# A change to a kernel

A Trainium2 kernel in raw Bass. Each change is traced through the code before it is run; then its result is given, and at the end why.

## The inputs

From the reference program:

~~~python
D_MODEL = 1024
BATCH = 1
SEQ = 256
DEPTH = 2
GRID_W = 64
CTX_LEN = 256
EPS = 1e-6
NEG_INF = -1e30
D_A = 1024
K_A = 3
N_HEADS = 8
N_KV = 2
HEAD_DIM = 128
GROUP = N_HEADS // N_KV
Q_W = N_HEADS * HEAD_DIM
KV_W = N_KV * HEAD_DIM
WINDOW = 128
BLOCK = 128
ROPE_THETA = 10000.0
D_C = 1024
K_C = 4
LRU_BLOCKS = 8
LRU_BS = D_C // LRU_BLOCKS
LRU_C = 8.0
D_D = 1024
K_D = 31
N_BRANCH = 4
D_FF = -(-8 * D_MODEL // (3 * 256)) * 256
SPLIT_SIZES = (D_A, D_A, D_A, Q_W, KV_W, KV_W, D_C, D_C, D_D, D_D, N_BRANCH * D_MODEL)
N_IN = 3 * D_A + Q_W + 2 * KV_W + 2 * D_C + 2 * D_D + N_BRANCH * D_MODEL
kernel_name = 'hybrid_parallel_dit_block'
_drawn_inputs = setup_inputs
def setup_inputs(seed: int = 0) -> dict:
    key = jax.random.key(seed)
    ks = iter(jax.random.split(key, 40))
    f32 = jnp.float32
    def nrm(shape, scale):
        return jax.random.normal(next(ks), shape, f32) * scale
    u = jax.random.uniform(next(ks), (DEPTH, 2, D_C), f32, 0.9, 0.999)
    s = u ** (1.0 / LRU_C)
    lam = jnp.log(s) - jnp.log1p(-s)
    return {
        'x': nrm((BATCH, SEQ, D_MODEL), 1.0),
        'c': nrm((BATCH, D_MODEL), 1.0),
        'ctx': nrm((BATCH, CTX_LEN, D_MODEL), 1.0),
        'c_ctx': nrm((D_MODEL,), 1.0),
        'w_mod': nrm((DEPTH, D_MODEL, 6 * D_MODEL), 0.5 * D_MODEL ** -0.5),
        'b_mod': nrm((DEPTH, 6 * D_MODEL), 0.02),
        'g_mix': 1.0 + nrm((DEPTH, D_MODEL), 0.02),
        'w_in': nrm((DEPTH, D_MODEL, N_IN), D_MODEL ** -0.5),
        'conv_a': nrm((DEPTH, K_A, D_A), K_A ** -0.5),
        'sink': nrm((DEPTH, N_HEADS), 0.5),
        'conv_c': nrm((DEPTH, K_C, D_C), K_C ** -0.5),
        'conv_c_b': nrm((DEPTH, D_C), 0.02),
        'lru_wa': nrm((DEPTH, 2, LRU_BLOCKS, LRU_BS, LRU_BS), LRU_BS ** -0.5),
        'lru_ba': nrm((DEPTH, 2, D_C), 0.02),
        'lru_wx': nrm((DEPTH, 2, LRU_BLOCKS, LRU_BS, LRU_BS), LRU_BS ** -0.5),
        'lru_bx': nrm((DEPTH, 2, D_C), 0.02),
        'lru_lam': lam,
        'conv_d': nrm((DEPTH, K_D, D_D), K_D ** -0.5),
        'conv_d_b': nrm((DEPTH, D_D), 0.02),
        'ln_d_g': 1.0 + nrm((DEPTH, D_D), 0.02),
        'ln_d_b': nrm((DEPTH, D_D), 0.02),
        'w_a_out': nrm((DEPTH, D_A, D_MODEL), D_A ** -0.5),
        'w_b_out': nrm((DEPTH, Q_W, D_MODEL), Q_W ** -0.5),
        'w_c_out': nrm((DEPTH, D_C, D_MODEL), D_C ** -0.5),
        'w_d_out': nrm((DEPTH, D_D, D_MODEL), D_D ** -0.5),
        'w_out': nrm((DEPTH, D_MODEL, D_MODEL), D_MODEL ** -0.5),
        'g_ffn': 1.0 + nrm((DEPTH, D_MODEL), 0.02),
        'w_ffn_in': nrm((DEPTH, D_MODEL, 2 * D_FF), D_MODEL ** -0.5),
        'w_ffn_out': nrm((DEPTH, D_FF, D_MODEL), D_FF ** -0.5),
        'g_final': 1.0 + nrm((D_MODEL,), 0.02),
    }
def setup_inputs(seed=0):
    import zlib
    import numpy as np
    out = dict(_drawn_inputs(seed))
    spreads = {}
    factors = {'g_mix': 3.714,
     'sink': 8.0,
     'lru_ba': 48.656,
     'lru_bx': 37.798,
     'conv_d_b': 38.489,
     'ln_d_g': 64.0,
     'ln_d_b': 64.0,
     'g_ffn': 7.502,
     'g_final': 8.419,
     'conv_c_b': 3.563}
    for name, (base, spread) in spreads.items():
        noise = np.random.default_rng([zlib.crc32(name.encode()), seed]).standard_normal(out[name].shape)
        drawn = base * np.exp(spread * noise) if base else spread * noise
        out[name] = jnp.asarray(drawn.astype(out[name].dtype))
    for name, factor in factors.items():
        out[name] = (out[name] * factor).astype(out[name].dtype)
    return out
~~~

## The kernel

This version passes the check below. Parts that the changes do not touch are left out, as marked.

~~~python
from contextlib import ExitStack
import numpy as np
import concourse.bass as bass
from concourse import mybir
P = 128
F32 = mybir.dt.float32
F32R = mybir.dt.float32r
ALU = mybir.AluOpType
ACT = mybir.ActivationFunctionType
AX = mybir.AxisListType
ds = bass.ds
DEPTH = 2
D = 1024
KC = D // P
NX = 256
NC = 256
NT = NX + NC
HEADS, KVH, HD = 8, 2, 128
SCALE = float(HD) ** -0.5
EPS = 1e-6
TAPS_A, TAPS_C, TAPS_D = 3, 4, 31
# ... lines 22 to 47 left out
POOL_WHOLE = ("c_in", "kv", "q", "d_in", "c_out", "b_out", "a_cu", "a_b", "a_out", "w_out")
# ... lines 49 to 58 left out
NPRM = _at
# ... lines 60 to 63 left out
LAYER_SLABS = sum(n for _, n in STAGES)
def pair_base(layer, stage):
    n = layer * LAYER_SLABS
    for name, k in STAGES:
        if name == stage:
# ... lines 69 to 75 stand in the diff
        self.sem = sem
        self.names = names.split()
        self.base = base
    def at(self, n, name):
        return n * len(self.names) + (self.base + self.names.index(name) + 1)
def build(nc, stream, modw, lruw, xT, cT, prm, rope, consts, outT):
    with ExitStack() as ctx:
        def sb(name, n, dt=F32):
            return ctx.enter_context(nc.sbuf_tensor(name, [P, n], dt))
        def sem(name):
            return ctx.enter_context(nc.semaphore(name))
        X = sb("X", KC * NT)
        HH = sb("HH", KC * NT, F32R)
        HL = sb("HL", KC * NT, F32R)
        ZH = sb("ZH", KC * NT, F32R)
        ZL = sb("ZL", KC * NT, F32R)
        S = sb("S", KC * NT)
        G = sb("G", KC * GW)
        CD = sb("CD", KC * NT)
        PADA = sb("PADA", 2 * GW)
# ... lines 96 to 98 left out
        TMP = sb("TMP", 7 * NT)
        PRM = sb("PRM", DEPTH * NPRM)
        ROPE = sb("ROPE", 2 * NX)
        CST = sb("CST", 5 * P + 2)
        MOD = sb("MOD", 2 * 48)
        AMP = sb("AMP", 2 * 2 * KC)
# ... lines 105 to 111 stand in the diff
        BD2 = sb("BD2", KC)
        SM = sb("SM", 3 * 14)
        PS = ctx.enter_context(nc.psum_tensor("PS", [P, 8, 512], F32))
        HB = LT[:, 32:64]
        EPSC, EPS4 = EPST[:, 0:1], EPST[:, 1:2]
        IDENT, ONES, ROT = CST[:, 0:P], CST[:, P:2 * P], CST[:, 2 * P:3 * P]
        TRI = [CST[:, 3 * P:4 * P], CST[:, 4 * P:5 * P]]
        SEL = CST[:, 5 * P:5 * P + 2]
        COS, SIN = ROPE[:, 0:NX], ROPE[:, NX:2 * NX]
        def tmp(i, a=0, b=NT):
            return TMP[:, i * NT + a:i * NT + b]
# ... lines 123 to 125 left out
        PR = [tmp(4), PADA[:, 0:NT]]
# ... lines 127 to 130 left out
        KR = [CD[:, 4 * NT:5 * NT], CD[:, 5 * NT:6 * NT]]
        QR = [[S[:, (6 + t) * NT + s * NX:(6 + t) * NT + s * NX + NX] for t in range(2)] for s in range(2)]
        def lru(n, j, w=NT):
            if n == KC - 1 and j in (0, 2):
                return row(CD, KC - 2 + j // 2, w)
            return (ALT[j] if n % 2 else S[:, j * NT:(j + 1) * NT])[:, 0:w]
        def ctx_first(ap):
            return ap.rearrange("p (c t) -> p c t", c=2)[:, ::-1]
        def par(l, name, i=0, n=1):
            return PRM[:, ds(i + (l * NPRM + _cols[name]), n)] if not isinstance(i, int) else \
                PRM[:, l * NPRM + _cols[name] + i:l * NPRM + _cols[name] + i + n]
        def row(t, j, w=NT, a=0):
            return t[:, j * NT + a:j * NT + a + w] if isinstance(j, int) else t[:, ds(j * NT + a, w)]
        def lc(j, n, d):
            return LC[:, ds(n + (16 * j + 8 * d), 1)]
        def hb(n):
            return HB[:, n:n + 1]
        def bank(b, w=NT, a=0):
            return PS[:, b, a:a + w]
        def seqs(ap, c):
            return ap.rearrange("p (c t) -> p c t", c=c)
# ... lines 152 to 157 left out
        SQUARES = [PADA[:, 0:NT], PADA[:, NT:2 * NT]]
# ... lines 159 to 161 left out
        tile_done = [sem(f"tile_done{s}") for s in range(2)]
# ... lines 163 to 167 left out
        in_loaded, par_loaded, lru_loaded = sem("in_loaded"), sem("par_loaded"), sem("lru_loaded")
        x_loaded, rope_loaded = [sem(f"x_loaded{j}") for j in range(2)], sem("rope_loaded")
# ... lines 170 to 173 left out
        def stage_sems(l):
            a = {}
            def st(name, names=""):
                a[name] = Steps(sem(f"{name}_{l}"), names)
# ... lines 178 to 184 stand in the diff
                for eng in "apvhs":
# ... lines 186 to 192 stand in the diff
            st("ci_h", "zh")
            st("ci_l", "zl")
            st("ci_p", "gates")
            st("ac_a", "c" if l else "c zh")
            st("ac_v", "c0 c1 c2" if l else "g c0 c1 c2")
# ... lines 198 to 221 left out
            tiles = range(KC)
# ... lines 223 to 255 left out
        def _(sp):
            def load(n, s):
                sp.dma_start(RAW[:, s * SLAB:(s + 1) * SLAB], slab_of(stream, n)).then_inc(raw_loaded[s], 16)
            def load_mod(n, s):
                sp.dma_start(CD[:, s * SLAB:(s + 1) * SLAB], slab_of(modw, n)).then_inc(mod_loaded[s], 16)
# ... lines 261 to 275 stand in the diff
            for l in range(DEPTH):
                for s in range(2):
                    sp.wait_ge(mod_used[s], MOD_FIRST // 2 if l == 0 else (l + 1) * NMOD // 2)
                sp.dma_start(CD[:, :], lruw[l]).then_inc(lru_loaded, 16)
                def loads(first, end, mods=0, use=0):
                    cuts = [pair_base(l, name) - 1 for name in ("d_in", "c_out", "b_out")]
# ... lines 282 to 334 left out
        def _(pe):
            def mm(out, lhs, rhs, start, stop):
                return nc.tensor.matmul(out, lhs, rhs, start=start, stop=stop)
# ... lines 338 to 355 left out
            def slab(m, s, ops, nk=KC, before=None, mods=(), ready=None, order=(0, 1), halves=2, columns_free=None):
                begin(m, s, halves)
                if ready is not None:
                    for k in range(nk):
                        pe.wait_ge(ready[0], (k + 1) * ready[1])
                        if k == KC // 2 and halves == 1:
                            second_half(m, s)
                        for t, (z, w) in enumerate(ops):
                            last = products(s, t, z, w, k, nk)
                            if k == nk - 1:
                                last.then_inc(tile_done[s], 1)
                    for j in range(2):
                        for slot, u in mods:
                            (mod_products, mod_columns)[j](slot, u)
                    return
                for j, t in enumerate(order):
                    z, w = ops[t]
                    for k in range(nk):
                        if before is not None and z is Z and (t == 0 or ops[0][0] is not Z):
                            before(k)
                        if j == 0 and k == KC // 2 and halves == 1:
                            second_half(m, s)
                        last = products(s, t, z, w, k, nk)
                    last.then_inc(tile_done[s], 1)
                    if j == 1 and columns_free is not None:
                        pe.wait_ge(*columns_free)
                    for slot, u in mods:
                        (mod_products, mod_columns)[j](slot, u)
# ... lines 384 to 419 left out
            H, Z = (HH, HL), (ZH, ZL)
# ... lines 421 to 443 left out
            pe.wait_ge(L[0]["n1_s"].sem, KC - 1)
# ... lines 445 to 469 left out
            for l in range(DEPTH):
# ... lines 471 to 480 left out
                        pe.wait_ge(a["ci_a"].sem, a["ci_a"].at(n - 1, "i1"))
# ... lines 482 to 490 left out
                def rotate(st_a, st_p, n, s):
                    for t in range(2):
                        if f"c{t}" in st_a.names:
# ... lines 494 to 500 stand in the diff
                begin(b, 1)
                for c in range(NT // P):
                    out = PS[:, 2 + c // 2, (c % 2) * 2 * P:(c % 2 + 1) * 2 * P]
                    for k in range(KC):
                        w0 = SLAB + k * 2 * P
                        h0 = k * NT + c * P
                        mm(out, HH[:, h0:h0 + P], WH[:, w0:w0 + 2 * P], k == 0, False)
                        mm(out, HH[:, h0:h0 + P], WL[:, w0:w0 + 2 * P], False, False)
                        last = mm(out, HL[:, h0:h0 + P], WH[:, w0:w0 + 2 * P], False, k == KC - 1)
                    if c % 2:
# ... lines 511 to 526 stand in the diff
                    if u == 0:
                        pe.wait_ge(a["di_qs"].sem, n + 1)
                    if u < 2:
                        last = mm(bank(4 + u), QS[s][u], KT[kv], True, True)
                    else:
                        for q in range(2):
                            last = mm(bank(6, NC, q * NC), QS[s][2 + q],
                                      KT[kv][:, NX:NT], True, True)
                    last.then_inc(a["di_s"].sem, 1)
                def turn(n, u):
# ... lines 537 to 540 left out
                def weigh(n, u, kv):
                    pe.wait_ge(da.sem, da.at(n, f"t{u}"))
                    if u < 2:
                        for q in range(4):
                            last = mm(bank(7, P, u * P), VT[kv][q], PT[u][:, q * P:(q + 1) * P], q == 0, q == 3)
                    else:
                        for q in range(2):
                            for r in range(2):
# ... lines 549 to 563 stand in the diff
                    for x, steps in parts + [("", 2 * KC)]:
                        for done in range(done, steps):
                            t, k = divmod(done, KC)
                            if done == KC // 2:
                                second_half(b + n // 2, s)
                            last = products(s, t, H, W, k)
# ... lines 570 to 579 stand in the diff
                stage(l, "c_out", [(H, W), (Z, W)], before=lambda k: pe.wait_ge(a["ci_l"].sem, k + 1), pairs=(0, 3))
                b = pair_base(l, "c_out") + 3
                for s in range(2):
                    slab(b, s, [(H, W), (Z, W)], order=(1, 0) if s else (0, 1), halves=1)
                stage(l, "b_out", [(H, W), (Z, W)], before=lambda k: pe.wait_ge(a["bz_l"].sem, a["bz_l"].at(k, "z")))
                stage(l, "a_cu", [(H, W), (H, W)])
# ... lines 586 to 619 left out
        def _(act):
            def fn(out, in_, f, **kw):
                return nc.scalar.activation(out, in_, f, **kw)
            def high(m, s):
                act.wait_ge(raw_loaded[s], 16 * m + 16)
                for h in range(2):
                    x = slice(s * SLAB + h * HALF, s * SLAB + (h + 1) * HALF)
                    fn(WH[:, x], RAW[:, x], ACT.Copy).then_inc(hi_done[s], 1)
            def tiles(m, s, t=1):
                act.wait_ge(tile_done[s], 2 * m + (t + 1))
            warmed = [0]
            def table(f):
                if warmed[0]:
                    act.wait_ge(table_set, warmed[0])
                fn(WARM[:, :], EPSC, f).then_inc(table_set, 1)
                warmed[0] += 1
# ... lines 636 to 691 left out
            def norm_high(l, nm, shift, c_all, some=None):
                na, nv = L[l][nm + "_a"].sem, L[l][nm + "_v"].sem
                for k in some or range(KC):
                    for c in range(c_all):
                        act.wait_ge(nv, 1 + k * c_all + c + 1)
                        fn(row(HH, k, NX, c * NX), row(S, k, NX, c * NX) if some else bank(2 + 2 * (k % 2) + c, NX), ACT.Identity,
                           bias=MOD[:, c * 48 + shift + k:c * 48 + shift + k + 1]).then_inc(na, 1)
            def decay(l):
                if l > 0:
                    act.wait_ge(L[l - 1]["lam_v"].sem, len(L[l - 1]["lam_v"].names))
                ls = L[l]["lam_a"].sem
                fn(LT[:, 0:16], par(l, "lam", 0, 16), ACT.Abs).then_inc(ls, 1)
                act.wait_ge(ls, 1)
# ... lines 705 to 710 stand in the diff
                    act.wait_ge(L[0]["n1_s"].sem, k - 2)
# ... lines 712 to 725 stand in the diff
                C = seqs_of(l)
                W = C * NX
                if l > 0:
                    norm_root(l, "n1", 2)
                    high(pair_base(l, "c_in"), 1)
# ... lines 731 to 733 left out
                av, aa = a["ci_v"], a["ci_a"]
# ... lines 735 to 737 left out
                def front(n):
                    s, m = n % 2, b + n // 2
                    act.wait_ge(tile_done[s], 2 * m + 1)
                    fn(padded(n, 2), seqs(bank(2 * s), 2), ACT.Copy).then_inc(fa.sem, 1)
                    tiles(m, s)
                    act.wait_ge(slab_out[1 - s], m + (1 + s))
# ... lines 744 to 751 stand in the diff
                    fn(seqs(tmp(4, 0, W), C), padded(n, C), ACT.Tanh, scale=GELU_C * GELU_A).then_inc(fa.sem, 1)
                def decays(n):
# ... lines 754 to 756 left out
                    for j, name in enumerate(("r", "i")):
                        for d in range(2):
                            out = lru(n, 2 * d + j)
                            fn(seqs(out, 2) if d else ctx_first(out), seqs(bank(4 + 2 * d + j), 2), ACT.Tanh, scale=0.5,
# ... lines 761 to 772 stand in the diff
                for n in range(KC):
                    s, m = n % 2, b + n // 2
# ... lines 775 to 777 left out
                    high(m + 1, s)
# ... lines 779 to 799 left out
                act.wait_ge(ks.sem, ks.at(0, "c0"))
# ... lines 801 to 807 left out
                def q_in(n, s, m):
                    qs = a["q_a"].sem
                    for t in range(2):
                        fn(QR[s][t], bank(2 * s + t, NX), ACT.Copy).then_inc(qs, 1)
                    if l == 0:
                        for t in range(2):
                            fn(row(CD, 2 * n + t, NC, NX), bank(2 * s + t, NC, NX), ACT.Copy).then_inc(qs, 1)
# ... lines 815 to 857 stand in the diff
                    if l > 0:
                        tiles(m, s)
                        high(m + 1, s)
                    act.wait_ge(dp.sem, dp.at(n, f"o{units - 1}"))
                    act.wait_ge(a["di_qs"].sem, n + 1)
                    fn(row(CD, n, W), bank(7, W), ACT.Copy).then_inc(da.sem, 1)
                    tiles(m, s)
                    fn(padded(n, C), seqs(bank(2 * s + 1, W), C), ACT.Tanh, scale=0.5).then_inc(da.sem, 1)
# ... lines 866 to 874 stand in the diff
                stage(l, "c_out", gate("co"), some=(0, 3))
                b = pair_base(l, "c_out") + 3
                tiles(b, 0)
                high(b + 1, 0)
                gate("co")(KC - 2, 0, b)
                act.wait_ge(tile_done[1], 2 * b + 1)
# ... lines 881 to 887 left out
                def a_cu(n, s, m):
                    sa, sv = a["ac_a"], a["ac_v"]
# ... lines 890 to 892 left out
                    act.wait_ge(sv.sem, sv.at(n, "c2"))
# ... lines 894 to 970 left out
        def _(dve):
            V = nc.vector
            def tt(out, x, y, op):
                return V.tensor_tensor(out, x, y, op)
            def stt(out, x, sc, y, op0, op1):
                return V.scalar_tensor_tensor(out, x, sc, y, op0, op1)
            def ts(out, x, s1, s2, op0, op1=None):
                return V.tensor_scalar(out, x, s1, s2, op0, op1) if op1 is not None else V.tensor_scalar(out, x, s1, None, op0)
            MUL, ADD, SUB, MAX = ALU.mult, ALU.add, ALU.subtract, ALU.max
# ... lines 980 to 999 left out
            def decay_rates(l):
                la, lv = L[l]["lam_a"], L[l]["lam_v"]
                k0, y, pos, z, z2 = (LT[:, 0:16], LT[:, 16:32], LT[:, 32:48], LT[:, 48:64], LT[:, 64:80])
# ... lines 1003 to 1005 left out
                dve.wait_ge(lv.sem, lv.at(0, "den"))
                V.reciprocal(z, k0).then_inc(lv.sem, 1)
                dve.wait_ge(lv.sem, lv.at(0, "inv"))
# ... lines 1009 to 1011 left out
                dve.wait_ge(lv.sem, lv.at(0, "z2"))
                ts(k0, z2, 1.0 / 15, None, MUL).then_inc(lv.sem, 1)
                for j in range(6, 0, -1):
                    dve.wait_ge(lv.sem, lv.at(0, f"p{j}"))
                    stt(k0, k0, 1.0 / (2 * j + 1), z2, ADD, MUL).then_inc(lv.sem, 1)
                dve.wait_ge(lv.sem, lv.at(0, "p0"))
                stt(k0, k0, 1.0, z, ADD, MUL).then_inc(lv.sem, 1)
# ... lines 1019 to 1025 stand in the diff
            V.memset(EPSC, EPS).then_inc(eps_set, 1)
            V.memset(EPS4, 4 * EPS).then_inc(eps_set, 1)
            V.memset(SILC[:, :], 0.0).then_inc(eps_set, 1)
            dve.wait_ge(eps_set, 3)
# ... lines 1030 to 1035 stand in the diff
                W = C * NX
                mv = a["mod_v"]
                def modulation(lo, hi, cols, names, which, g, off):
                    dve.wait_ge(mod_cols, cols)
                    for c in range(2):
                        tt(MOD[:, c * 48 + lo:c * 48 + hi], PS[:, 4, 0:96].rearrange("p (n c) -> p c n", c=2)[:, c, lo:hi],
                           par(l, "b_mod", lo, hi - lo), ADD).then_inc(mv.sem, 1)
                    dve.wait_ge(mv.sem, mv.at(0, names[0]))
                    for c in range(2 if names[1] else 0):
                        stt(AMP[:, (2 * which + c) * KC:(2 * which + c + 1) * KC],
# ... lines 1046 to 1059 stand in the diff
                    dve.wait_ge(na, KC + 1)
# ... lines 1061 to 1072 stand in the diff
                        for c in range(2):
                            tt(MOD[:, c * 48:c * 48 + 16].rearrange("p (h n) -> p h n", h=2)[:, :, 2 * p:2 * p + 2],
                               PS[:, 4, 0:32].rearrange("p (h n c) -> p c h n", h=2, c=2)[:, c, :, 2 * p:2 * p + 2],
                               par(l, "b_mod", 0, 16).rearrange("p (h n) -> p h n", h=2)[:, :, 2 * p:2 * p + 2], ADD).then_inc(mv.sem, 1)
# ... lines 1077 to 1123 left out
                def conv(out, src_at, n, c, name, taps, step, first_bias=None, some=None):
                    o = seqs(out, c)
                    for k in some or range(taps):
# ... lines 1127 to 1129 left out
                        elif k == 0:
                            ins = ts(o, src, w, None, MUL)
                        else:
                            ins = stt(o, src, w, o, MUL, ADD)
                        step(k, ins)
                av, aa = a["ci_v"], a["ci_a"]
                fa, fv = a["cf_a"], a["cf_v"]
                ar = a["ci_r"]
# ... lines 1138 to 1157 left out
                def gelu(n):
                    s = n % 2
                    dve.wait_ge(fa.sem, fa.at(n, "th"))
                    stt(padded(n, C), seqs(tmp(4, 0, W), C), 1.0, seqs(bank(2 * s + 1, W), C), ADD, MUL).then_inc(slab_out[s], 1)
                def weights(n):
                    for d in range(2):
# ... lines 1164 to 1180 stand in the diff
                def outputs(n):
                    dve.wait_ge(ar.sem, ar.at(n, "h1"))
                    tt(seqs(lru(n, 0, W), C), ctx_first(lru(n, 4))[:, 0:C], seqs(lru(n, 5, W), C), ADD).then_inc(ar.sem, 1)
                    dve.wait_ge(ar.sem, ar.at(n, "rec"))
                    dve.wait_ge(slab_out[n % 2], b + n // 2 + 2)
                    stt(seqs(lru(n, 5, W), C), seqs(lru(n, 0, W), C), 0.25, padded(n, C), MUL, MUL).then_inc(ar.sem, 1)
# ... lines 1187 to 1190 left out
                for n in range(KC):
                    front(n)
                    if n > 1:
                        scans(n - 2)
                    gelu(n)
                    if n > 1:
                        outputs(n - 2)
                    if n > 0:
# ... lines 1199 to 1210 stand in the diff
                        sa = a[which + "_a"]
                        dve.wait_ge(sa.sem, sa.at(n, "sg"))
                        if first:
                            tt(row(S, n, W), tmp(at + s, 0, W), bank(2 * s + 1, W), MUL).then_inc(slab_out[s], 1)
                        else:
                            sv = a[which + "_v"]
                            dve.wait_ge(slab_out[1 - s], m + (1 + s))
                            tt(bank(7, W), tmp(s, 0, W), bank(2 * s + 1, W), MUL).then_inc(sv.sem, 1)
                            dve.wait_ge(sv.sem, sv.at(n, "t"))
                            tt(row(S, n, W), row(S, n, W), bank(7, W), ADD).then_inc(slab_out[s], 1)
                    return body
                def cosines(sa, sv, n, s, out):
                    for t in range(2):
# ... lines 1224 to 1234 stand in the diff
                dve.wait_ge(av.sem, av.at(KC - 1, "iu1"))
                for t in range(2):
                    if t == 0:
                        dve.wait_ge(a["kv_a"].sem, a["kv_a"].at(0, "c0"))
                    else:
# ... lines 1240 to 1305 stand in the diff
                        for t in range(2):
                            j = 2 * i + t
                            acc = seqs(bank(4 + i % 2, W, t * W) if l else bank(4 + 2 * (i % 2) + t, W), C)
                            w = par(l, "conv_d", j + 8 * k)
                            out = seqs(row(CD, j, W), C) if k == TAPS_D - 1 else acc
                            if k > 0:
                                dve.wait_ge(sv, 2 * conv_order().index((i, k - 1)) + t + 1)
                            if k == 0:
                                ins = ts(out, padded(j, C, -(TAPS_D // 2)), w, BD2[:, j:j + 1], MUL, ADD)
                            else:
                                ins = stt(out, padded(j, C, k - TAPS_D // 2), w, acc, MUL, ADD)
# ... lines 1317 to 1503 left out
def slab_tiles(w, c0, c1=None, r0=0):
# ... lines 1505 to 1511 left out
    at = dict(zip(("a_b", "a_c", "a_u", "q", "k", "v", "r_g", "r_u", "d_v", "d_g", "gl"),
                  np.cumsum([0, D, D, D, D, 256, 256, D, D, D, D])))
# ... lines 1514 to 1542 left out
    inv = (10000.0 ** (-np.arange(0, half, 2, dtype=np.float32) / half)).astype(np.float32)
    tok = np.arange(NX)
    row_, col = (tok // 64).astype(np.float32), (tok % 64).astype(np.float32)
    ar, ac = row_[:, None] * inv, col[:, None] * inv
# ... lines 1547 to 1566 left out
    stream, modw, lruw, prm = [], [], [], []
# ... lines 1568 to 1580 left out
    rope, consts = constants()
# ... lines 1582 to 1591 left out
~~~

## The check

Each version is built for the chip and then run in the instruction-level simulator with its race detector on. The run must end, and the outputs must be finite and agree with the reference within bounds. A version can fail by a data race, a semaphore race, a deadlock, NaN or inf, wrong values, a read of memory that it has not written, or a refusal by the build. The simulator fills memory that was never written with NaN and refuses most reads of bytes that still belong to an earlier tile. The race detector takes semaphore waits and drains, with what follows from them, as order. Queue order serves between TensorE's matmuls and transposes, except in the row-tile case below; on another engine it does not order a compute instruction's write after an earlier compute instruction's read, whatever the distance. It also counts as data races, when nothing orders them, two engines on one PSUM bank and 32-partition quadrant, reads included; two matmuls from different row tiles of one tiling mode into one bank and quadrant; and two Pool instructions in which different Q7 cores both read or both write the same 16 partitions, the cores being counted from each operand's start partition. A wait on an engine's compute instruction covers its earlier compute instructions. Most reads of SBUF or PSUM bytes last written under another tensor's name are refused, padding included.

## Change 1, to the kernel above

~~~diff
--- before.py
+++ after.py
@@ -69,7 +69,7 @@
             return n // 2
         n += k
     raise KeyError(stage)
-ATTENTION = [[("t0", 6), ("t1", 9), ("o0", 9), ("t2", 13), ("o1", 13), ("n0", 14), ("o2", 16)],
+ATTENTION = [[("t0", 8), ("t1", 10), ("o0", 11), ("t2", 13), ("o1", 14), ("o2", 16)],
              [("t0", 12), ("t1", 14), ("o0", 16), ("o1", 16)]]
 class Steps:
     def __init__(self, sem, names, base=0):
@@ -105,7 +105,7 @@
         CIN = sb("CIN", 2 * KC)
         SILC = sb("SILC", 32 * KC)
         SG = sb("SG", 2 * KC)
-        LC = sb("LC", 3 * 16)
+        LC = sb("LC", 2 * 16)
         LT = sb("LT", 5 * 16)
         EPST = sb("EPST", 2)
         WARM = sb("WARM", 1)
@@ -178,7 +178,7 @@
             def both(name, names, turns):
                 a[name] = Steps(sem(name), names) if l == 0 else Steps(L[0][name].sem, names, turns * len(names.split()))
             st("lam_a", "abs exp")
-            st("lam_v", "pos den inv z z2 p6 p5 p4 p3 p2 p1 p0 log sp c0 c1 c2 hb")
+            st("lam_v", "pos den inv z z2 p6 p5 p4 p3 p2 p1 p0 log sp c0 c1 hb")
             first = " ".join(f"m0_{p} m1_{p} a0_{p} a1_{p}" for p in range(KC // 2)) + " pad" if l == 0 else "m0 m1 a0 a1"
             st("mod_v", f"b2 {first} m2 m3 m4 m5 a2 a3")
             for nm in ("n1", "n2"):
@@ -186,7 +186,7 @@
                     st(f"{nm}_{eng}")
             st("cf_a", "ru sq th")
             st("cf_v", "u0 u1 u2 u3 p")
-            st("ci_a", "r0 r1 i0 i1 t0 t1 a0 a1 e0 e1")
+            st("ci_a", "r0 r1 i0 i1 t0 t1 a0 a1")
             st("ci_s", "s0 s1")
             st("ci_v", "iu0 iu1 w0 w1")
             st("ci_r", "b0 b1 h0 h1 rec y")
@@ -261,15 +261,14 @@
             def slab_of(t, n):
                 return t[n] if isinstance(n, int) else t[ds(n, 1)]
             sp.dma_start(CIN[:, :], cT).then_inc(in_loaded, 16)
+            sp.dma_start(CST[:, :], consts).then_inc(par_loaded, 16)
+            sp.dma_start(PRM[:, :], prm).then_inc(par_loaded, 16)
             for j in range(2):
                 part = slice(j * KC // 2 * NT, (j + 1) * KC // 2 * NT)
                 sp.dma_start(X[:, part], xT[:, part]).then_inc(x_loaded[j], 16)
-            sp.dma_start(CST[:, :], consts).then_inc(par_loaded, 16)
-            sp.dma_start(PRM[:, :], prm).then_inc(par_loaded, 16)
+            load(0, 0)
             for j, n in enumerate(MOD_ORDER):
                 sp.dma_start(MOD_HOMES[j], slab_of(modw, n)).then_inc(first_loaded[j // 2], 16)
-                if j == 1:
-                    load(0, 0)
             sp.wait_ge(mod_used[0], 2)
             load(1, 1)
             sp.dma_start(ROPE[:, :], rope).then_inc(rope_loaded, 16)
@@ -494,7 +493,7 @@
                             pe.wait_ge(st_a.sem, st_a.at(n, f"c{t}"))
                         else:
                             out_of(pe, l, "kv", 0)
-                        mm(bank(4 + 2 * s + t, NX), ROT, KR[t][:, 0:NX] if st_a is a["kv_a"] else QR[s][t], True, True).then_inc(st_p.sem, 1)
+                        mm(bank(6 + s, NX, t * NX), ROT, KR[t][:, 0:NX] if st_a is a["kv_a"] else QR[s][t], True, True).then_inc(st_p.sem, 1)
                 b = pair_base(l, "kv")
                 slab(b, 0, [(H, NT), (H, NT)], halves=1)
                 gates(KC - 1)
@@ -511,16 +510,6 @@
                         last.then_inc(tile_done[1], 1)
                 pe.wait_ge(a["ci_a"].sem, a["ci_a"].at(KC - 1, "i1"))
                 rotate(a["kv_a"], a["kv_p"], 0, 0)
-                b = pair_base(l, "q")
-                slab(b, 0, [(H, W), (H, W)], halves=1)
-                for n in range(1, 4):
-                    slab(b + n // 2, n % 2, [(H, W), (H, W)], halves=1)
-                    if n == 1:
-                        pe.wait_ge(a["kv_v"].sem, a["kv_v"].at(0, "s1"))
-                    rotate(a["q_a"], a["q_p"], n - 1, (n - 1) % 2)
-                pe.wait_ge(a["q_v"].sem, a["q_v"].at(1, "s1"))
-                rotate(a["q_a"], a["q_p"], 3, 1)
-                b = pair_base(l, "d_in")
                 units = 3 if l == 0 else 2
                 dv, da, dp = a["di_v"], a["di_a"], a["di_p"]
                 def scores(n, u, kv, s):
@@ -549,15 +538,27 @@
                                 last = mm(bank(7, P, NX + q * P), VT[kv][2 + r],
                                           PT[0][:, (2 * q + r) * P:(2 * q + r + 1) * P], r == 0, r == 1)
                     last.then_inc(dp.sem, 1)
-                ahead = units == 3
+                b = pair_base(l, "q")
+                slab(b, 0, [(H, W), (H, W)], halves=1)
+                for n in range(1, 4):
+                    slab(b + n // 2, n % 2, [(H, W), (H, W)], halves=1)
+                    if n == 1:
+                        pe.wait_ge(a["kv_v"].sem, a["kv_v"].at(0, "s1"))
+                    if n == 3:
+                        for u in range(2):
+                            scores(0, u, 0, 0)
+                        pe.wait_ge(a["q_v"].sem, a["q_v"].at(0, "s1"))
+                    rotate(a["q_a"], a["q_p"], n - 1, (n - 1) % 2)
+                pe.wait_ge(a["q_v"].sem, a["q_v"].at(1, "s1"))
+                rotate(a["q_a"], a["q_p"], 3, 1)
+                b = pair_base(l, "d_in")
                 for n in range(HEADS):
                     kv, s = n // (HEADS // KVH), n % 2
-                    parts = [x for x in ATTENTION[l] if x[0] != "n0" or n + 1 < HEADS]
+                    parts = list(ATTENTION[l])
                     if n == 0:
-                        pe.wait_ge(a["q_v"].sem, a["q_v"].at(2, "s1"))
                         parts = [("s2", 4)] + parts if units == 3 else parts
-                    for u in range(units):
-                        if u == 1 or (n > 0 if u == 2 else n == 0 or not ahead):
+                    else:
+                        for u in range(units):
                             scores(n, u, kv, s)
                     begin(b + n // 2, s, 1)
                     done = 0
@@ -570,10 +571,8 @@
                             if k == KC - 1:
                                 last.then_inc(tile_done[s], 1)
                         done = steps
-                        if x == "n0":
-                            scores(n + 1, 0, (n + 1) // (HEADS // KVH), 1 - s)
-                        elif x and x[0] == "s":
-                            pe.wait_ge(a["q_v"].sem, a["q_v"].at(3, "s1"))
+                        if x and x[0] == "s":
+                            pe.wait_ge(a["q_v"].sem, a["q_v"].at(2, "s1"))
                             scores(n, 2, kv, s)
                         elif x:
                             turn(n, int(x[1])) if x[0] == "t" else weigh(n, int(x[1]), kv)
@@ -705,6 +704,8 @@
                 fn(LT[:, 16:32], LT[:, 0:16], ACT.Exp, scale=-1.0).then_inc(ls, 1)
             act.wait_ge(in_loaded, 16)
             fn(SG[:, :], CIN[:, :], ACT.Sigmoid).then_inc(sigmoid_c, 1)
+            act.wait_ge(par_loaded, 32)
+            decay(0)
             for k in range(KC):
                 act.wait_ge(x_loaded[k // (KC // 2)], 16)
                 if k > 2:
@@ -712,14 +713,11 @@
                 fn(SQUARES[k % 2] if k else tmp(1), row(X, k), ACT.Square).then_inc(L[0]["n1_a"].sem, 1)
             act.wait_ge(eps_set, 3)
             table(ACT.Sqrt)
+            high(0, 0)
             norm_root(0, "n1", 2)
-            act.wait_ge(par_loaded, 32)
-            decay(0)
             for p in range(MOD_FIRST // 2):
                 for s in range(2):
                     mod_rows(s, p)
-                if p == 0:
-                    high(0, 0)
                 norm_high(0, "n1", 0, 2, range(2 * p, 2 * p + 2))
             for l in range(DEPTH):
                 a = L[l]
@@ -744,8 +742,8 @@
                     fn(tmp(4, 0, W), bank(2 * s + 1, W), ACT.Square).then_inc(fa.sem, 1)
                 def roots(n):
                     for d in range(2):
-                        act.wait_ge(av.sem, av.at(n, f"w{d}"))
-                        fn(lru(n, 2 * d), lru(n, 2 * d), ACT.Sqrt).then_inc(a["ci_s"].sem, 1)
+                        act.wait_ge(aa.sem, aa.at(n, f"a{d}"))
+                        fn(lru(n, 2 * d), lru(n, 4 + d), ACT.Sqrt).then_inc(a["ci_s"].sem, 1)
                 def gelu(n):
                     s = n % 2
                     act.wait_ge(fv.sem, fv.at(n, "p"))
@@ -761,12 +759,9 @@
                                bias=hb(n + 16 * j + 8 * d)).then_inc(aa.sem, 1)
                     for d in range(2):
                         act.wait_ge(aa.sem, aa.at(n, f"r{d}"))
-                        fn(lru(n, 4 + d), lru(n, 2 * d), ACT.Tanh, scale=lc(2, n, d), bias=lc(2, n, d)).then_inc(aa.sem, 1)
+                        fn(lru(n, 4 + d), lru(n, 2 * d), ACT.Tanh, scale=lc(1, n, d), bias=lc(1, n, d)).then_inc(aa.sem, 1)
                     for d in range(2):
                         fn(lru(n, 6 + d), lru(n, 2 * d), ACT.Exp, scale=lc(0, n, d), bias=lc(0, n, d)).then_inc(aa.sem, 1)
-                    for d in range(2):
-                        act.wait_ge(aa.sem, aa.at(n, f"a{d}"))
-                        fn(lru(n, 2 * d), lru(n, 2 * d), ACT.Exp, scale=lc(1, n, d), bias=lc(1, n, d)).then_inc(aa.sem, 1)
                 def z_high(n):
                     act.wait_ge(a["ci_r"].sem, a["ci_r"].at(n, "y"))
                     fn(row(ZH, n, W), lru(n, 5, W), ACT.Copy).then_inc(a["ci_h"].sem, 1)
@@ -815,43 +810,51 @@
                 b = pair_base(l, "q")
                 act.wait_ge(a["kv_p"].sem, 2)
                 act.wait_ge(a["kv_v"].sem, a["kv_v"].at(0, "a1"))
-                for n in range(4):
-                    tiles(b + n // 2, n % 2)
-                    q_in(n, n % 2, b + n // 2)
-                    high(b + n // 2 + 1, n % 2)
-                    if n == 0:
-                        z_high(KC - 1)
-                table(ACT.Exp)
                 dv, da, dp = a["di_v"], a["di_a"], a["di_p"]
                 units = 3 if l == 0 else 2
                 def stage_q(n, s):
                     fn(row(S, 2 + s, W), row(CD, n, W), ACT.Copy).then_inc(a["di_qs"].sem, 1)
+                for n in range(4):
+                    tiles(b + n // 2, n % 2)
+                    q_in(n, n % 2, b + n // 2)
+                    if n < 3:
+                        high(b + n // 2 + 1, n % 2)
+                    if n == 0:
+                        z_high(KC - 1)
+                    if n == 2:
+                        act.wait_ge(a["q_v"].sem, a["q_v"].at(0, "s0"))
+                        stage_q(0, 0)
+                        table(ACT.Exp)
+                def probs(n, u):
+                    sm = 14 * u
+                    act.wait_ge(dv.sem, dv.at(n, f"n{u}"))
+                    if u < 2:
+                        fn(PR[u], bank(4 + u), ACT.Exp, scale=SCALE, bias=SM[:, sm + 4:sm + 5],
+                           accum_out=SM[:, sm + 6:sm + 7]).then_inc(da.sem, 1)
+                    else:
+                        for q in range(2):
+                            fn(PR[0][:, q * NC:(q + 1) * NC], bank(6, NC, q * NC), ACT.Exp, scale=SCALE,
+                               bias=SM[:, sm + 4 + q:sm + 5 + q], accum_out=SM[:, sm + 6 + q:sm + 7 + q]).then_inc(da.sem, 1)
+                    act.wait_ge(dv.sem, dv.at(n, f"f{u}"))
+                    q = 2 if u == 2 else 1
+                    fn(SM[:, sm + 8:sm + 8 + q], SM[:, sm + 8:sm + 8 + q], ACT.Exp).then_inc(da.sem, 1)
+                for u in range(2):
+                    probs(0, u)
+                high(b + 2, 1)
                 def d_in(n, s, m, more=True):
-                    def probs(u):
-                        sm = 14 * u
-                        act.wait_ge(dv.sem, dv.at(n, f"n{u}"))
-                        if u < 2:
-                            fn(PR[u], bank(4 + u), ACT.Exp, scale=SCALE, bias=SM[:, sm + 4:sm + 5],
-                               accum_out=SM[:, sm + 6:sm + 7]).then_inc(da.sem, 1)
-                        else:
-                            for q in range(2):
-                                fn(PR[0][:, q * NC:(q + 1) * NC], bank(6, NC, q * NC), ACT.Exp, scale=SCALE,
-                                   bias=SM[:, sm + 4 + q:sm + 5 + q], accum_out=SM[:, sm + 6 + q:sm + 7 + q]).then_inc(da.sem, 1)
-                        act.wait_ge(dv.sem, dv.at(n, f"f{u}"))
-                        q = 2 if u == 2 else 1
-                        fn(SM[:, sm + 8:sm + 8 + q], SM[:, sm + 8:sm + 8 + q], ACT.Exp).then_inc(da.sem, 1)
                     def turned(u):
                         act.wait_ge(dp.sem, dp.at(n, f"t{u}"))
                         if u == 2:
                             act.wait_ge(dp.sem, dp.at(n, "o0"))
                         fn(PT[u % 2], bank(4 + u), ACT.Copy).then_inc(da.sem, 1)
-                    probs(0)
-                    probs(1)
+                    for u in range(2):
+                        if n > 0:
+                            probs(n, u)
                     if more:
                         stage_q(n + 1, 1 - s)
                     turned(0)
                     if units == 3:
-                        probs(2)
+                        probs(n, 2)
                     turned(1)
                     if units == 3:
                         turned(2)
@@ -866,9 +869,7 @@
                     if l == 0:
                         high(m + 1, s)
                 b = pair_base(l, "d_in")
-                act.wait_ge(a["q_v"].sem, a["q_v"].at(0, "s0"))
-                stage_q(0, 0)
-                act.wait_ge(a["q_v"].sem, a["q_v"].at(3, "s1"))
+                act.wait_ge(a["q_v"].sem, a["q_v"].at(2, "s1"))
                 for n in range(KC):
                     d_in(n, n % 2, b + n // 2, more=n < KC - 1)
                 table(ACT.Sigmoid)
@@ -1019,7 +1020,7 @@
                 dve.wait_ge(lv.sem, lv.at(0, "log"))
                 stt(k0, k0, 2.0, pos, MUL, ADD).then_inc(lv.sem, 1)
                 dve.wait_ge(lv.sem, lv.at(0, "sp"))
-                for j, f in enumerate((-4.0, -8.0, 4.0)):
+                for j, f in enumerate((-4.0, 2.0)):
                     ts(LC[:, 16 * j:16 * j + 16], k0, f, None, MUL).then_inc(lv.sem, 1)
                 ts(HB, par(l, "ba", 0, 32), 0.5, None, MUL).then_inc(lv.sem, 1)
                 dve.wait_ge(lv.sem, lv.at(0, "hb"))
@@ -1030,6 +1031,7 @@
             dve.wait_ge(sigmoid_c, 1)
             tt(SILC[:, :].rearrange("p (k c) -> p k c", c=32)[:, :, 0:2], CIN[:, :].rearrange("p (k c) -> p k c", c=2),
                SG[:, :].rearrange("p (k c) -> p k c", c=2), MUL).then_inc(silu_c, 1)
+            dve.wait_ge(par_loaded, 32)
             for l in range(DEPTH):
                 a = L[l]
                 C = seqs_of(l)
@@ -1046,14 +1048,6 @@
                             MOD[:, c * 48 + off:c * 48 + off + KC], 1.0, par(l, g, 0, KC), ADD, MUL).then_inc(mv.sem, 1)
                     if names[1]:
                         dve.wait_ge(mv.sem, mv.at(0, names[1]))
-                if l == 0:
-                    sums, squared = a["n1_s"].sem, a["n1_a"].sem
-                    for k in range(1, KC):
-                        dve.wait_ge(squared, k + 1)
-                        if k > 1:
-                            dve.wait_ge(sums, k - 1)
-                        tt(tmp(1), tmp(1), SQUARES[k % 2], ADD).then_inc(sums, 1)
-                    dve.wait_ge(par_loaded, 32)
                 ts(BD2[:, :], par(l, "conv_d_b", 0, KC), 2.0, None, MUL).then_inc(mv.sem, 1)
                 def inverse_root(nm, c_all, out=None):
                     na, nv = a[nm + "_a"].sem, a[nm + "_v"].sem
@@ -1061,12 +1055,18 @@
                     V.reciprocal(out if out is not None else bank(7, c_all * NX), tmp(0, 0, c_all * NX)).then_inc(nv, 1)
                     dve.wait_ge(nv, 1)
                 if l == 0:
+                    for s in range(2):
+                        dve.wait_ge(x_loaded[s], 16)
+                    sums, squared = a["n1_s"].sem, a["n1_a"].sem
+                    for k in range(1, KC):
+                        dve.wait_ge(squared, k + 1)
+                        if k > 1:
+                            dve.wait_ge(sums, k - 1)
+                        tt(tmp(1), tmp(1), SQUARES[k % 2], ADD).then_inc(sums, 1)
                     rows = G[:, :].rearrange("p (k n) -> p k n", n=GW)
                     V.memset(rows[:, KC - 1:KC, PAD + NX:PAD + NX + 2 * PAD], 0.0).then_inc(slab_out[0], 1)
                     V.memset(rows[:, KC - 1:KC, GW - PAD:GW], 0.0).then_inc(slab_out[1], 1)
                     inverse_root("n1", 2, tmp(1))
-                    for s in range(2):
-                        dve.wait_ge(x_loaded[s], 16)
                     nv, na, nh = a["n1_v"].sem, a["n1_a"].sem, a["n1_h"].sem
                     for p in range(KC // 2):
                         dve.wait_ge(mod_cols, 2 * p + 2)
@@ -1164,17 +1164,22 @@
                         dve.wait_ge(aa.sem, aa.at(n, f"i{d}"))
                         u, i = tmp(n % 2), lru(n, 2 * d + 1)
                         stt(seqs(i, 2), seqs(i, 2), 1.0, seqs(u, 2) if d else ctx_first(u), ADD, MUL).then_inc(av.sem, 1)
-                def rests(n):
+                def sums(n):
                     for d in range(2):
-                        dve.wait_ge(aa.sem, aa.at(n, f"e{d}"))
-                        stt(lru(n, 2 * d), lru(n, 2 * d), 1.0, lru(n, 4 + d), ADD, MUL).then_inc(av.sem, 1)
+                        dve.wait_ge(aa.sem, aa.at(n, f"a{d}"))
+                        dve.wait_ge(av.sem, av.at(n, f"iu{d}"))
+                        x = lru(n, 2 * d + 1)
+                        stt(x, lru(n, 6 + d), 1.0, x, ADD, MUL).then_inc(av.sem, 1)
+                def driven(n, d):
+                    return bank(4 + d) if n == KC - 1 else lru(n, 2 * d + 1)
                 def scans(n):
                     for d in range(2):
                         dve.wait_ge(a["ci_s"].sem, a["ci_s"].at(n, f"s{d}"))
-                        tt(lru(n, 2 * d + 1), lru(n, 2 * d + 1), lru(n, 2 * d), MUL).then_inc(ar.sem, 1)
+                        dve.wait_ge(av.sem, av.at(n, f"w{d}"))
+                        tt(driven(n, d), lru(n, 2 * d + 1), lru(n, 2 * d), MUL).then_inc(ar.sem, 1)
                     for d in range(2):
                         dve.wait_ge(ar.sem, ar.at(n, f"b{d}"))
-                        h, x, c = (lru(n, j) for j in (4 + d, 2 * d + 1, 6 + d))
+                        h, x, c = lru(n, 4 + d), driven(n, d), lru(n, 6 + d)
                         if d:
                             h, x, c = h[:, ::-1], x[:, ::-1], c[:, ::-1]
                         V.tensor_tensor_scan(h, c, x, 0.0, MUL, ADD).then_inc(ar.sem, 1)
@@ -1199,12 +1204,12 @@
                         weights(n - 1)
                     lows(n + 2)
                     if n > 0:
-                        rests(n - 1)
+                        sums(n - 1)
                 z_out(KC - 3)
                 scans(KC - 2)
                 outputs(KC - 2)
                 weights(KC - 1)
-                rests(KC - 1)
+                sums(KC - 1)
                 z_out(KC - 2)
                 def gated(which, first=False, at=0):
                     def body(n, s, m):
@@ -1224,11 +1229,12 @@
                         dve.wait_ge(sa.sem, sa.at(n, f"x{t}" if "x0" in sa.names else f"c{t}"))
                         tt(out(t), bank(2 * s + t, NX), COS, MUL).then_inc(*((slab_out[s], 1) if t else (sv.sem, 1)))
                 def turned(sv, sp_, n, s, out):
+                    dve.wait_ge(sp_.sem, sp_.at(n, "r1"))
                     for t in range(2):
-                        dve.wait_ge(sp_.sem, sp_.at(n, f"r{t}"))
-                        tt(bank(4 + 2 * s + t, NX), bank(4 + 2 * s + t, NX), SIN, MUL).then_inc(sv.sem, 1)
+                        turn = bank(6 + s, NX, t * NX)
+                        tt(turn, turn, SIN, MUL).then_inc(sv.sem, 1)
                         dve.wait_ge(sv.sem, sv.at(n, f"b{t}"))
-                        tt(out(t), out(t), bank(4 + 2 * s + t, NX), ADD).then_inc(sv.sem, 1)
+                        tt(out(t), out(t), turn, ADD).then_inc(sv.sem, 1)
                 b = pair_base(l, "kv")
                 kv = a["kv_v"]
                 dve.wait_ge(rope_loaded, 16)
@@ -1240,66 +1246,69 @@
                         out_of(dve, l, "kv", 0)
                     tt(KT[t][:, 0:NX], KR[t][:, 0:NX], COS, MUL).then_inc(kv.sem, 1)
                 turned(kv, a["kv_p"], 0, 0, lambda t: KT[t][:, 0:NX])
+                def query(n, t):
+                    return row(CD, 2 * n + t, NX)
                 b = pair_base(l, "c_in")
-                scans(KC - 1)
-                outputs(KC - 1)
-                for n in range(4):
-                    m = pair_base(l, "q") + n // 2
-                    dve.wait_ge(tile_done[n % 2], 2 * m + 2)
-                    cosines(a["q_a"], a["q_v"], n, n % 2, lambda t: row(CD, 2 * n + t, NX))
+                for n in range(3):
+                    dve.wait_ge(tile_done[n % 2], 2 * (pair_base(l, "q") + n // 2) + 2)
+                    cosines(a["q_a"], a["q_v"], n, n % 2, lambda t: query(n, t))
                     if n == 0:
+                        scans(KC - 1)
+                        outputs(KC - 1)
                         z_out(KC - 1)
-                    turned(a["q_v"], a["q_p"], n, n % 2, lambda t: row(CD, 2 * n + t, NX))
+                    if n < 2:
+                        turned(a["q_v"], a["q_p"], n, n % 2, lambda t: query(n, t))
                 dv, da = a["di_v"], a["di_a"]
                 units = 3 if l == 0 else 2
-                def d_in_slab(n, s, m):
+                def scalars(u):
+                    q = 2 if u == 2 else 1
+                    return (SM[:, 14 * u + 2 * j:14 * u + 2 * j + q] for j in range(7))
+                def maxima(n, u):
                     sink = par(l, "sink", n)
-                    def scalars(u):
-                        q = 2 if u == 2 else 1
-                        return (SM[:, 14 * u + 2 * j:14 * u + 2 * j + q] for j in range(7))
-                    def step(ins, n, name):
+                    def step(ins, name):
                         ins.then_inc(dv.sem, 1)
                         dve.wait_ge(dv.sem, dv.at(n, name))
-                    def maxima(n, u, sink):
-                        mx, mm_, nm, _, es, _, _ = scalars(u)
-                        dve.wait_ge(a["di_s"].sem, a["di_s"].at(n, f"s{u}"))
-                        if u < 2:
-                            far = bank(4 + u, P, (1 - u) * P)
-                            step(tt(far, far, TRI[u], ADD), n, f"k{u}")
-                            step(V.reduce_max(mx, bank(4 + u), AX.X), n, f"m{u}")
-                        else:
-                            step(V.reduce_max(mx, seqs(bank(6), 2), AX.X), n, "m2")
-                        step(ts(mm_, mx, SCALE, sink, MUL, MAX), n, f"s{u}")
-                        ts(nm, mm_, -1.0, None, MUL).then_inc(dv.sem, 1)
-                        ts(es, mm_, -1.0, sink, MUL, ADD).then_inc(dv.sem, 1)
-                    ahead = units == 3
+                    mx, mm_, nm, _, es, _, _ = scalars(u)
+                    dve.wait_ge(a["di_s"].sem, a["di_s"].at(n, f"s{u}"))
+                    if u < 2:
+                        far = bank(4 + u, P, (1 - u) * P)
+                        step(tt(far, far, TRI[u], ADD), f"k{u}")
+                        step(V.reduce_max(mx, bank(4 + u), AX.X), f"m{u}")
+                    else:
+                        step(V.reduce_max(mx, seqs(bank(6), 2), AX.X), "m2")
+                    step(ts(mm_, mx, SCALE, sink, MUL, MAX), f"s{u}")
+                    ts(nm, mm_, -1.0, None, MUL).then_inc(dv.sem, 1)
+                    ts(es, mm_, -1.0, sink, MUL, ADD).then_inc(dv.sem, 1)
+                for u in range(2):
+                    maxima(0, u)
+                dve.wait_ge(tile_done[1], 2 * (pair_base(l, "q") + 1) + 2)
+                turned(a["q_v"], a["q_p"], 2, 0, lambda t: query(2, t))
+                cosines(a["q_a"], a["q_v"], 3, 1, lambda t: query(3, t))
+                turned(a["q_v"], a["q_p"], 3, 1, lambda t: query(3, t))
+                def d_in_slab(n, s, m):
+                    def step(ins, name):
+                        ins.then_inc(dv.sem, 1)
+                        dve.wait_ge(dv.sem, dv.at(n, name))
                     for u in range(units):
-                        if u > 0 or not ahead or (isinstance(n, int) and n == 0):
-                            maxima(n, u, sink)
+                        if n > 0 or u == 2:
+                            maxima(n, u)
                     for u in range(units):
                         _, _, _, dn, es, d2, rd = scalars(u)
                         dve.wait_ge(da.sem, da.at(n, f"e{u}"))
-                        step(tt(d2, dn, es, ADD), n, f"d{u}")
-                        step(V.reciprocal(rd, d2), n, f"r{u}")
+                        step(tt(d2, dn, es, ADD), f"d{u}")
+                        step(V.reciprocal(rd, d2), f"r{u}")
                         if u < 2:
                             ts(PR[u], PR[u], rd, None, MUL).then_inc(dv.sem, 1)
                         else:
                             for j in range(2):
                                 h = PR[0][:, j * NC:(j + 1) * NC]
                                 ts(h, h, SM[:, 14 * u + 12 + j:14 * u + 13 + j], None, MUL).then_inc(dv.sem, 1)
-                    if ahead and n + 1 < HEADS:
-                        maxima(n + 1, 0, par(l, "sink", n + 1))
                     dve.wait_ge(tile_done[s], 2 * m + 2)
                     dve.wait_ge(da.sem, da.at(n, "th"))
                     stt(padded(n, C), padded(n, C), 1.0, seqs(bank(2 * s, W), C), ADD, MUL).then_inc(slab_out[s], 1)
                 b = pair_base(l, "d_in")
-                if units == 3:
-                    for n in range(KC):
-                        d_in_slab(n, n % 2, n // 2 + b)
-                else:
-                    with dve.Fori(0, KC // 2) as i:
-                        for s in range(2):
-                            d_in_slab(2 * i + s, s, i + b)
+                for n in range(KC):
+                    d_in_slab(n, n % 2, n // 2 + b)
                 def conv_d(taps):
                     sv = a["cd"].sem
                     for i, k in taps:
~~~

### Trace

1. Hunks in order.
 - `ATTENTION[0]` loses `n0`; its step counts move.
 - `LC` shrinks to 32 columns. `lam_v` loses `c2`, `ci_a` loses `e0 e1`.
 - SP loads `CST`/`PRM` before `X`, and `load(0, 0)` before the mod slabs.
 - `rotate` writes `bank(6 + s, NX, t * NX)`.
 - PE issues `scores(0, 0)` and `scores(0, 1)` inside the q loop; other heads issue every unit at slab start.
 - ACT moves `decay(0)` and `high(0, 0)` earlier, takes sqrt of the tanh, and moves `stage_q(0, 0)`, `probs(0, u)` and `high(b + 2, 1)`.
 - DVE gets two decay constants, later square sums, `sums`, `driven`, a reordered q phase with early `maxima(0, u)`, and no `Fori`.

2. LRU algebra. With k0 the softplus and r the gate tanh, a = exp(-4·k0·(r+1)). `lc(1)` holds 2·k0, so t = tanh(-ln a / 2) = (1-a)/(1+a). Then sqrt(t)·(1+a) = sqrt(1-a²), the multiplier the old form gave as sqrt of tanh(-ln a)·(1+a²). The factor 2.0 is right. The largest `lc` index is 7 + 16 + 8 = 31, inside 32 columns.

3. LRU counts. `decays` now increments r0 r1 i0 i1 t0 t1 a0 a1, eight for eight names. `lam_v` gives c0, c1, hb after `sp`: two `LC` writes and one `HB`. `sums` increments `av` twice, for w0 and w1, after iu0 and iu1. These agree.

4. LRU hazards. `roots` writes `lru(n, 2 * d)`, which t and a read on ACT. Does queue order alone separate them? It waits `aa.at(n, f"a{d}")`, which covers t0, t1 and that a. The scan overwrites `lru(n, 4 + d)` after both `ci_s` waits, so the sqrt has read it. `sums` waits both a and iu before its in-place update; `scans` waits w. Closed.

5. `driven(7, d)` is bank 4 or 5. The product has SBUF inputs and a fp32 PSUM output. The scan has one PSUM tensor input beside an SBUF one; the Trainium skill allows at most one from PSUM for a VectorE instruction, so it is legal. The gates of n = 7 sat in banks 4 to 7, but ACT's a0 and a1 follow r and i, and DVE waits them. The next writer of bank 4 is `scores(0, 0)`, which waits `di_qs` 1. ACT issues that after `z_high(KC - 1)`, which waited y of n = 7, behind both scans. No collision.

6. Moving `scans(KC - 1)` after `cosines(0)`: can it deadlock with ACT? ACT finishes `q_in(0)` before it reaches `z_high`, so cosines is satisfied, then y is produced. `outputs` uses the late-bound `b`; `b = pair_base(l, "c_in")` still stands just before it, and the loop spells the q base inline. `lru(7, 0)` and `lru(7, 2)` are CD rows 6 and 7, overwritten only by query 3, whose ACT and DVE writes follow y. Closed.

7. Rotation banks: kv in 6, q0 in 6, q1 in 7, q2 in 6, q3 in 7. Both halves share a bank, so DVE reading half 0 while PE writes half 1 would collide; `turned` waits `r1` before either. The second start flag clears only bits, and half 0 is already a finished single matmul.
 Reuse waits: kv_v s1 before q0, q_v(0) s1 before q2, q_v(1) s1 before q3. For q1 the last bank 7 reader is the i1 gate, waited on before the kv rotation.

8. `scores(0, u)` early. KT[0]'s rotated half is waited on by `kv_v s1` at n == 1. `stage_q(0, 0)` reads CD row 0, complete at `s0`; its upper half for l = 0 came from ACT, and the DVE cosines waited x0 before s0. S row 2 was `lru(6, 2)`, read long before s0. Whoever fills KT's context half is in lines left out; if ACT or DVE does it in the kv phase, `di_qs` covers it.

9. `scores(0, 2)` writes bank 6 after `q_v.at(2, "s1")`, so q2's turn is read. But q3's turn stays in bank 7, and the old q_v(3) wait is gone: does `weigh(0, 0)` overtake DVE there? It waits da t0, from ACT after dp t0. `turn` is left out, yet it must follow DVE's normalised PR (dv q0), and that multiply sits behind `turned(..., 3, 1, ...)` in DVE's program. For l = 0 there is a printed proof too: `turned(1)` and later ACT steps follow `probs(0, 2)`, but t0 itself rests on that wait of `turn`. The chain holds if `turn` waits for its operand, which the unchanged kernel needs too.

10. ACT's wait drops from q_v(3) to q_v(2). `stage_q(6)` reads CD row 6 (query 3) during `d_in(5)`, after `probs(5, 1)`, whose dv waits follow query 3 on DVE. Rows 1 to 5 are covered by q_v(2) s1.

11. Counter order. dv runs maxima 0, 1, 2, then d/r/q for each head: the early pair comes first for n = 0, so the sequence is unchanged. da, di_s and dp likewise keep their order, dp's being t0 t1 o0 t2 o1 o2. q_v runs a, b0, s0, b1, s1 per n, with 2's turn before 3's cosine.

12. Deadlock walk, l = 0. PE finishes slab 3, then scores; ACT staged at n == 2 after s0, and s0 needs `rotate(0)` at PE n == 1. DVE maxima get di_s; `turned(2)` gets rotate 2; `cosines(3)` needs ACT `q_in(3)`, which precedes `probs`. PE slab 0 of d_in needs `high(b + 2, 0)`, done at n == 2, and slab_out[0] from `cosines(2)`. s2 comes at step 4 after q_v(2). `high(b + 2, 1)` follows probs(0), which need only maxima(0). WH slot 1 is free since `tiles(b + 1, 1)`. No cycle. l = 1 is the same without s2.

13. Middle head n = 3: PE writes banks 4 to 6 at slab start. Head 2's last `weigh` waited t2, so ACT has read those banks. `stage_q(4)` overwrites S row 2 after dv n1 of head 3, which follows head 2's scores on PE. The SM scalars of head 2 were read before waited steps. At n = 7, `more` is false and nothing runs ahead.

14. PR[0] is tmp(4) and PR[1] is PADA, written earlier now. If ALT overlaps them, `z_high(7)` and `z_out(7)` precede: the di_qs increment follows the first, and maxima follow the second.

15. Startup. par_loaded reaches 32 through two DMAs, both waited on. The square sums still use squared k+1 and sums k-1. The `sums` function rebinds a name whose semaphore use is over by then. `MOD_HOMES` is left out; a clash with WH slot 0 for the earlier `high(0, 0)` cannot be read off, and the old order loaded RAW slot 0 with no mod wait.

16. Forecast: no printed line fails. The riskiest new access is `driven(7, d)` in banks 4 and 5 against the early scores, closed by y, `z_high` and `di_qs`. What remains is unseen: `turn`'s wait and the mod homes. A pass is expected; a data race is the likeliest miss.

Verdict before the run: it passes the check (chance of passing: 77 in 100).

### Result

The version passed the check. It also gave the right result on a Trainium2 chip.

## Why change 1 passed

A near version failed with a data race:

~~~text
RaceCondition: Single-core race (core 0)
READ(PS) without proper synchronization with prior op WRITE(PS) which is DVE instruction #268, but this READ is only synchronized with DVE instructions through #266.
Prior Instruction I-14291 : DVE TensorTensor wait:S[q_p_0]>=6 out=[dt.float32@PS_set+3072:[[4096, 128], [1, 256]]] in=[dt.float32@PS_set+3072:[[4096, 128], [1, 256]], dt.float32@ROPE_set+256:[[512, 128], [1, 256]]] op=AluOpType.mult  update:S[q_v_0]++1
[cut]
~~~

From that version to this one:

~~~diff
--- before.py
+++ after.py
@@ -1283,7 +1283,7 @@
                     maxima(0, u)
                 dve.wait_ge(tile_done[1], 2 * (pair_base(l, "q") + 1) + 2)
+                turned(a["q_v"], a["q_p"], 2, 0, lambda t: query(2, t))
                 cosines(a["q_a"], a["q_v"], 3, 1, lambda t: query(3, t))
-                for n in range(2, 4):
-                    turned(a["q_v"], a["q_p"], n, n % 2, lambda t: query(n, t))
+                turned(a["q_v"], a["q_p"], 3, 1, lambda t: query(3, t))
                 def d_in_slab(n, s, m):
                     def step(ins, name):
~~~

The version holds because `turned(a["q_v"], a["q_p"], 2, 0, ...)` precedes `cosines(a["q_a"], a["q_v"], 3, 1, ...)`. On `q_v` each n makes five increments: one from `cosines` (its second goes to `slab_out`), then b0, s0, b1, s1. After queries 0 and 1 the count is 10, and `cosines(2)` makes it 11. The multiply of query 2 makes it 12, which is what `at(n, "b0")` asks for, so the following add reads a finished product.

The near version ran `cosines` of query 3 first. That increment alone made 12, so the wait for b0 passed before the multiply had finished. The message fits: PS+3072 is bank 6, offset 0 (6 × 512), `q_p_0>=6` is r1 of query 2, and the ROPE operand is `SIN`. The writer is #268, while the read is covered only through #266, likely the first cosine of query 3. The reader is not printed; it is likely the `ADD` into `out(t)`.

The deciding rule comes from the code: `at` counts positions, so increments must occur in the order of the names. The Trainium skill adds that VectorE program order does not make a same-engine read-after-write safe.

The trace in hindsight. The forecast was right. Step 11 decided it with "with 2's turn before 3's cosine", though without the count, and step 16 ranked `driven(7, d)` as riskiest instead. Step 9 is false in "there is a printed proof too": `turned(0)` stands before `probs(n, 2)` in `d_in`, and `weigh(0, 0)` waits only t0, so the steps after `probs(0, 2)` prove nothing for it. Step 9's remaining argument rests on the left-out `turn`. Step 8 (KT's context half), step 14 (ALT) and step 15 (`MOD_HOMES`) rest on left-out lines too. The pass settles these doubts for the checker.

To carry over. When calls that increment one positional semaphore are reordered, recount the increments in issue order against each `at(n, name)`; a later item's increment placed early lets a wait pass one step too soon.
